# A change to a kernel

A Trainium2 kernel in raw Bass. Each change is traced through the code before it is run; then its result is given, and at the end why.

## The inputs

From the reference program:

~~~python
D_MODEL = 1024
BATCH = 1
SEQ = 512
DEPTH = 1
SSD_EXPAND = 2
D_INNER = SSD_EXPAND * D_MODEL
SSD_HEAD_DIM = 64
SSD_HEADS = D_INNER // SSD_HEAD_DIM
SSD_GROUPS = 8
SSD_STATE = 128
SSD_CONV = 5
SSD_CHUNK = 128
CONV_DIM = D_INNER + 2 * SSD_GROUPS * SSD_STATE
ATTN_HEAD_DIM = 64
ATTN_Q_HEADS = D_MODEL // ATTN_HEAD_DIM
ATTN_KV_HEADS = 4
ATTN_WIDTH = ATTN_Q_HEADS * ATTN_HEAD_DIM
KV_WIDTH = ATTN_KV_HEADS * ATTN_HEAD_DIM
WINDOW = 128
BLOCK = 128
N_BUCKETS = 32
MAX_DISTANCE = 128
D_FF = 4 * D_MODEL
EPS = 1e-6
IN_SPLITS = (D_INNER, CONV_DIM, 2 * SSD_HEADS, ATTN_WIDTH, KV_WIDTH, KV_WIDTH, 2 * D_MODEL)
N_IN = sum(IN_SPLITS)
N_MEM = 256
MIX_WIDTH = D_MODEL
M_HEADS = 4
M_WIDTH = MIX_WIDTH // 2
M_DV = M_WIDTH // M_HEADS
M_DK = M_DV // 2
CONV_K = 4
CHUNK = 64
F_BIAS_LO = 3.0
F_BIAS_HI = 6.0
A_HEADS = 4
A_DV = 128
A_WIDTH = A_HEADS * A_DV
Q_LORA = 256
KV_LORA = 128
NOPE_DIM = 128
ROPE_DIM = 64
A_QK = NOPE_DIM + ROPE_DIM
ROPE_THETA = 10000.0
X_HEADS = 4
def setup_inputs(seed=0):
    out = dict(first_inputs(seed))
    for name, value in second_inputs(seed + 1).items():
        if name != "x":
            out[name + "_2"] = value
    return out
def setup_inputs(seed=0):
    import zlib
    import numpy as np
    out = dict(_drawn_inputs(seed))
    spreads = {}
    factors = {'d_skip': 2.787,
     'attn_sink': 8.0,
     'norm_mix_g_2': 4.614,
     'conv_b_2': 7.895,
     'b_igate_2': 64.0,
     'm_out_g_2': 8.0,
     'cq_norm_g_2': 8.0,
     'ckv_norm_g_2': 6.325,
     'qk_norm_q_2': 8.0,
     'qk_norm_k_2': 8.0,
     'a_out_g_2': 7.409,
     'norm_x_g_2': 8.0,
     'norm_mem_g_2': 8.0,
     'xq_norm_g_2': 8.0,
     'xk_norm_g_2': 8.0,
     'norm_ffn_g_2': 4.51}
    for name, (base, spread) in spreads.items():
        noise = np.random.default_rng([zlib.crc32(name.encode()), seed]).standard_normal(out[name].shape)
        drawn = base * np.exp(spread * noise) if base else spread * noise
        out[name] = __import__('jax').numpy.asarray(drawn.astype(out[name].dtype))
    for name, factor in factors.items():
        out[name] = (out[name] * factor).astype(out[name].dtype)
    return out
~~~

## The kernel

This version passes the check below. Parts that the changes do not touch are left out, as marked.

~~~python
from contextlib import ExitStack
import numpy as np
import concourse.bass as bass
from concourse import mybir
F32 = mybir.dt.float32
F32R = mybir.dt.float32r
I32 = mybir.dt.int32
ALU = mybir.AluOpType
ACT = mybir.ActivationFunctionType
AX = mybir.AxisListType
P = 128
S = 512
# ... lines 13 to 28 left out
BUCKETS, WINDOW = 32, 128
# ... lines 30 to 37 left out
def build_program(nc, io, out):
    ctx = ExitStack()
    with ctx:
# ... lines 41 to 48 left out
        w_hi = sb("w_hi", [P, 2, 2048], F32R)
        w_lo = sb("w_lo", [P, 2, 2048], F32R)
# ... lines 51 to 54 left out
        banks = [ctx.enter_context(nc.psum_tensor(f"bank{i}", [P, 512], F32)) for i in range(8)]
# ... lines 56 to 75 left out
        def A(off, n):
            return arena[:, off:off + n]
# ... lines 78 to 173 left out
        class Linear:
            made = []
            panels = blocks = 0
            def __init__(self, n, kb, w, offs, src):
                self.n, self.kb, self.w, self.offs, self.src = n, kb, w, offs, src
                self.parts = 1
                self.p0, self.b0, self.nb = Linear.panels, Linear.blocks, len(offs)
                Linear.panels += n
                Linear.blocks += n * len(offs)
# ... lines 183 to 207 left out
        L_ssd_out = tall(io["w_ssd_out"][0], 0, D)
        L_attn, L_gate_attn = [], []
        def gate_panel(b):
            return Linear(1, DB, P, [0], column_panels(w_in, GATE0 + D + b * P, 1, P))
        for g in range(KV_HEADS):
            L_attn.append((Linear(1, DB, 256, [0, 128], column_panels(w_in, Q0 + g * 256, 1)),
                           pair(K0 + g * 64, V0 + g * 64, 64)))
            Linear.blocks += 1
            if g:
                L_gate_attn.append(gate_panel(g - 1))
        for b in range(KV_HEADS - 1, DB):
            L_gate_attn.append(gate_panel(b))
        L_attn_out = full(io["w_attn_out"][0], D)
        L_o = full(io["w_o"][0], D)
        def mlp_linears(w1, w2):
            w1v = rows_of(w1)
            out = []
            for half in range(2):
                out.append((Linear(8, DB, 256, [0, 128], column_panels(w1v, half * 2048, 8)),
                            tall(w2, half * 16, D)))
            return out
        L_mlp = [mlp_linears(io["w_mlp_in"][0], io["w_mlp_out"][0])]
        L_if = Linear(1, DB, 132, [0, 4], lambda i: w_in2[:, :, IF0:IF0 + 132])
        L_m = [Linear(2, DB, 256, [0, 128], column_panels(w_in2, c0, 2)) for c0 in (0, 512, 1024)]
        L_qm = Linear(1, 4, 64, [], lambda i: io["wq_m_2"][0].rearrange("h p e -> p h e"))
        L_km = Linear(1, 4, 64, [], lambda i: io["wk_m_2"][0].rearrange("h p e -> p h e"))
        for L in (L_qm, L_km):
            L.nb = 4
            Linear.blocks += 4
        L_km.b0 = L_qm.b0 + 4
        L_cq = Linear(1, DB, 256, [0, 128], lambda i: w_in2[:, :, CQ0:CQ0 + 256])
        L_ckv = Linear(1, DB, 256, [64, 128], lambda i: w_in2[:, :, IN2 - 256:IN2])
        uq_offs = [o for h in range(A_HEADS) for o in (A_QK * h, A_QK * h + 64)]
        L_uq = Linear(1, 2, 768, uq_offs, lambda i: rows_of(io["w_uq_2"][0]))
        L_ukv = Linear(1, 1, 1024, [128 * j for j in range(8)], lambda i: rows_of(io["w_ukv_2"][0]))
        L_out2 = full(io["w_out_2"][0], D)
        L_kvx = full(io["wkv_x_2"][0], D)
        L_qx = full(io["wq_x_2"][0], 512)
        wo_x = rows_of(io["wo_x_2"][0])
        L_ox = Linear(2, 4, 512, [0, 128, 256, 384], column_panels(wo_x, 0, 2, 512))
        L_mlp.append(mlp_linears(io["w_ff1_2"][0], io["w_ff2_2"][0]))
        raw_landed = [sem("raw_landed0"), sem("raw_landed1")]
        split_hi = sem("split_hi")
        split_ready = sem("split_ready")
        acc_ready = sem("acc_ready")
        acc_free = sem("acc_free")
        const_loaded = sem("const_loaded")
        const_made = sem("const_made")
        stage_done = sem("stage_done")
        x_loaded = sem("x_loaded")
        load_done = sem("load_done")
        out_stored = sem("out_stored")
        bias_stored = sem("bias_stored")
        mem_saved, mem_loaded, mem_hi, mem_lo = sem("mem_saved"), sem("mem_loaded"), sem("mem_hi"), sem("mem_lo")
        bias_loaded = [sem(f"bias_loaded{r}") for r in range(REP)]
        dve_steps = sem("dve_steps")
        def landed_at(panel):
            return 16 * sum(L.parts * len([i for i in range(L.n) if L.p0 + i <= panel and (panel - L.p0 - i) % 2 == 0])
                            for L in Linear.made)
        def last_block(panel):
            for L in Linear.made:
                if L.p0 <= panel < L.p0 + L.n:
                    if L in (L_uq, L_ukv):
                        return L_uq.b0 + 16
                    return L.b0 + (panel - L.p0 + 1) * L.nb
            raise ValueError(panel)
        stage_at = {}
        def stage_end(eng, name):
            n = stage_at.get(name, 0) + 1
            stage_at[name] = n
            eng.drain().then_inc(stage_done, 1)
            eng.wait_ge(stage_done, 3 * n)
        steps = {"dve": 0}
        def dve_link(ins):
            steps["dve"] += 1
            ins.then_inc(dve_steps, 1)
            nc.vector.wait_ge(dve_steps, steps["dve"])
        def counted(semaphore, before):
            return lambda k: (semaphore, before + k + 1)
        def pe_panel(pe, L, i, j0, X, koff=0, ntok=S, only=None, ready=None, ks=None):
# ... lines 288 to 293 stand in the diff
            for j, off in enumerate(L.offs):
                if only is not None and j != only:
                    continue
                blk = L.b0 + i * L.nb + j
                bank = banks[(L.b0 + j0 * L.nb + j) % 4]
                if (not isinstance(blk, int) or blk >= 4) and ks[0] == 0:
                    pe.wait_ge(acc_free, blk - 3)
                for k in ks:
                    c = k * L.w + off
                    wh, wl = w_hi[:, slot, c:c + P], w_lo[:, slot, c:c + P]
                    if ready and j == j0 == 0:
                        pe.wait_ge(*ready(k))
                    for n, (a, b) in enumerate(((wh, xh), (wh, xl), (wl, xh))):
                        mm = pe.matmul(bank[:, 0:ntok], a, b[:, koff + k, 0:ntok],
# ... lines 308 to 313 stand in the diff
            pe.wait_ge(split_ready, L.p0 + i + 1)
            for j in range(T // 2):
                if only is not None and j != only:
                    continue
                blk = L.b0 + i * L.nb + j
                pe.wait_ge(acc_free, blk - 3)
                for t in range(2):
                    tok = slice((2 * j + t) * P, (2 * j + t + 1) * P)
                    for k in range(L.kb):
                        wh, wl = (w[:, slot, k * L.w:(k + 1) * L.w] for w in (w_hi, w_lo))
                        for n, (a, b) in enumerate(((xh, wh), (xl, wh), (xh, wl))):
                            mm = pe.matmul(banks[blk % 4][:, t * L.w:(t + 1) * L.w], a[:, k, tok], b,
                                           start=(k == 0 and n == 0), stop=(k == L.kb - 1 and n == 2))
                mm.then_inc(acc_ready, 1)
        def pe_linear(pe, L, X, koff=0, ntok=S, ready=None):
# ... lines 329 to 337 stand in the diff
        def acc(L, b, p0=0, p1=P, n=S):
            return banks[(L.b0 + b) % 4][p0:p1, 0:n]
        warmed = sem("warmed")
        preloads = {"n": 0}
        def preload(act, func):
            if preloads["n"]:
                act.wait_ge(warmed, preloads["n"])
            preloads["n"] += 1
            act.activation(warm[:], one[:], func).then_inc(warmed, 1)
        h_x = (h_hi, h_lo)
        a_x = (a_hi, a_lo)
        a_upper_x = (a_hi[:, 8:16, :], a_lo[:, 8:16, :])
        tp_ready, tp_hi, tp_free = sem("tp_ready"), sem("tp_hi"), sem("tp_free")
        tp_n = {"pe": 0, "act": 0, "dve": 0}
        def pe_to_features(pe, src, tiles, nb, ring=banks[4:8], ready=None, first=0):
            for b in range(first, nb):
                if ready:
                    pe.wait_ge(*ready(b))
                n = tp_n["pe"]
                tp_n["pe"] += 1
                if b >= len(ring):
                    pe.wait_ge(tp_free, n + 1 - len(ring))
                for t in range(tiles):
                    mm = pe.transpose(ring[b % len(ring)][:, t * P:(t + 1) * P], src[:, t, b * P:(b + 1) * P], ident[:])
                mm.then_inc(tp_ready, 1)
        def act_to_features(act, dst, d0, nb, gain, tiles, ring=banks[4:8]):
            for b in range(nb):
                n = tp_n["act"]
                tp_n["act"] += 1
                act.wait_ge(tp_ready, n + 1)
                scale = gain(b) if gain else 1.0
                act.activation(dst[0][:, d0 + b, 0:tiles * P], ring[b % len(ring)][:, 0:tiles * P], ACT.Copy,
                               scale=scale).then_inc(tp_hi, 1)
        def dve_to_features(dve, dst, d0, nb, gain, tiles, ring=banks[4:8]):
            for b in range(nb):
                n = tp_n["dve"]
                tp_n["dve"] += 1
                dve.wait_ge(tp_hi, n + 1)
                src = ring[b % len(ring)][:, 0:tiles * P]
                hi = dst[0][:, d0 + b, 0:tiles * P].bitcast(F32)
                lo = dst[1][:, d0 + b, 0:tiles * P]
                if gain:
                    ins = dve.scalar_tensor_tensor(lo, src, gain(b), hi, ALU.mult, ALU.subtract)
                else:
                    ins = dve.tensor_tensor(lo, src, hi, ALU.subtract)
                ins.then_inc(tp_free, 1)
        rs_sum, rs_var, rs_sqrt, rs_x = sem("rs_sum"), sem("rs_var"), sem("rs_sqrt"), sem("rs_x")
        rs_n = {"act": 0, "dve": 0}
        rsx_n = {"pe": 0, "dve": 0}
        ss, var, rstd = small[:, 0:16], small[:, 16:32], small[:, 32:48]
        def act_row_stats(act, pieces, n, landed=None):
            c = rs_n["act"]
            rs_n["act"] += 1
            for i, (src, scratch) in enumerate(pieces):
                if landed:
                    act.wait_ge(landed[i], 16)
                act.activation(scratch, src, ACT.Square, accum_out=ss[:, i:i + 1])
            act.drain().then_inc(rs_sum, 1)
            act.wait_ge(rs_var, c + 1)
            act.activation(rstd[:, 0:n], var[:, 0:n], ACT.Sqrt).then_inc(rs_sqrt, 1)
        def dve_row_stats(dve, n, width, per=1):
            c = rs_n["dve"]
            rs_n["dve"] += 1
            dve.wait_ge(rs_sum, c + 1)
            src = ss[:, 0:n]
            if per > 1:
                dve_link(dve.tensor_reduce(var[:, 0:n], ss[:, 0:n * per].rearrange("p (n k) -> p n k", k=per), AX.X, ALU.add))
                src = var[:, 0:n]
            dve.tensor_scalar(var[:, 0:n], src, 1.0 / width, EPS, ALU.mult, ALU.add).then_inc(rs_var, 1)
            dve.wait_ge(rs_sqrt, c + 1)
            dve_link(dve.reciprocal(rstd[:, 0:n], rstd[:, 0:n]))
        def gain_of(name):
            return lambda b: colv(name, b)
        YA = A(4096, 4096).rearrange("p (b s) -> p b s", b=8)
        eps_col = small[:, 64:65]
        nx_sq, nx_acc, nx_sum, nx_root, nx_hi, nx_lo, nx_add = (sem(f"nx_{k}") for k in ("sq", "acc", "sum", "root", "hi", "lo", "add"))
        NSQ, NACC, NROOT = [A(8192, 512), A(8704, 512)], A(9216, 512), A(9728, 512)
        nx_diag, nx_row, nx_post = sem("nx_diag"), sem("nx_row"), sem("nx_post")
        nstat, NROW = small[:, 104:104 + T], banks[5]
        NORM_AT = {"pre_mlp": 0, "mix2": DB, "norm_x": 2 * DB, "ffn": 3 * DB}
# ... lines 418 to 470 left out
        def unscaled_act(act, gain, ready, dst=h_x, slow=False):
            for b in range(DB):
                act.wait_ge(*ready(b))
# ... lines 474 to 491 left out
        def residual_dve(dve, L, dst, gain):
            for b in range(DB + 1):
                if b < DB:
                    dve.wait_ge(acc_ready, L.b0 + b + 1)
# ... lines 496 to 525 left out
        def start_pe(pe):
            pe.wait_ge(x_scaled, T)
            for b in range(DB + 1):
                if b < DB:
                    pe_to_features(pe, XIN, T, b + 1, first=b)
                if b:
                    pe_panel(pe, L_dt, 0, 0, h_x, ready=counted(tp_free, 0), ks=range(b - 1, b))
# ... lines 533 to 566 left out
        def act_evac(act, L, dst):
            for b in range(L.n * L.nb):
                act.wait_ge(acc_ready, L.b0 + b + 1)
# ... lines 570 to 582 left out
        def dt_stage_pe(pe):
# ... lines 584 to 593 left out
            for n, m in enumerate((m_le[:], m_ge[:], m_gt[:].bitcast(F32), m_lt[:].bitcast(F32))):
# ... lines 595 to 597 left out
        def dt_stage_act(act):
            act.wait_ge(acc_ready, L_dt.b0 + 1)
# ... lines 600 to 677 left out
        def conv_center_act(act, g, b):
            L, j = ssd_block(L_ssd[g], b)
            cb = conv_column(g, b)
            act.wait_ge(acc_ready, L.b0 + j + 1)
# ... lines 682 to 699 left out
        def conv_act(act, g, b):
# ... lines 701 to 705 left out
            else:
                act.wait_ge(acc_ready, L.b0 + j + 1)
# ... lines 708 to 722 left out
        def tok_act(act, g):
            x_ = XTOK[g % 2]
            dsts = (btok, x_[:, :, 0:128], x_[:, :, 128:256])
            for n, (b, bank) in enumerate(TOK):
# ... lines 727 to 759 left out
        def chunk_scores_pe(pe, g, c):
# ... lines 761 to 766 left out
            if g < FAST:
                pairs = [(m[:], DECAYS[u % 2][2 * d + i]) for d, m in enumerate((m_gt, m_lt)) for i in range(2)]
            else:
                pairs = [(m_gt[:].bitcast(F32), RF), (m_lt[:].bitcast(F32), RB)]
            for i, (m, decay) in enumerate(pairs):
# ... lines 772 to 810 left out
        def chunk_masks_pool(pool, g, c):
# ... lines 812 to 817 left out
            for d, m in enumerate((m_le, m_ge)):
# ... lines 819 to 822 left out
        for g in range(GROUPS):
            p = L_ssd[g][2].p0
            for c, k in enumerate((2, 3, 4, 4)):
# ... lines 826 to 874 left out
        def gate_act(act, L, b, dst, c0):
            act.wait_ge(acc_ready, L.b0 + b + 1)
# ... lines 877 to 883 left out
        def ssd_block_pe(pe, g, b):
            if g < GROUPS:
                L, j = ssd_block(L_ssd[g], b)
                (pe_panel if b < 4 else pe_panel_tokens)(pe, L, 0, 0, h_x, only=j)
            else:
                pe_panel(pe, L_gate_ssd, b // 2, b // 2, h_x, only=b % 2)
# ... lines 890 to 993 left out
        def ssd_out_dve(dve):
# ... lines 995 to 1000 left out
            for b in range(DB):
                dve.wait_ge(acc_ready, L_ssd_out.b0 + b + 1)
# ... lines 1003 to 1009 left out
        def unit_memory(off, n=512):
            return [A(off + i * n, n) for i in range(4)], [A(off + (4 + i) * n, n) for i in range(2)]
# ... lines 1012 to 1014 left out
        def attn_pe(pe, units, mem, hooks=None):
            n0 = at_base["pe"]
            at_base["pe"] += len(units)
            def scores(u):
# ... lines 1019 to 1024 left out
                for i, (qT, kT) in enumerate(w["q"]):
                    mm = pe.matmul(score_bank[n % 2][:, 0:w["n"]], qT, kT, start=(i == 0), stop=(i == len(w["q"]) - 1))
                mm.then_inc(at_s, 1)
            def turn(u):
# ... lines 1029 to 1032 left out
                nb = units[u]["n"] // P
                for j in range(nb):
                    mm = pe.transpose(turn_bank[:, j * P:(j + 1) * P], mem[0][n % 4][:, j * P:(j + 1) * P], ident[:])
                mm.then_inc(at_t, 1)
            def weigh(u):
# ... lines 1038 to 1044 left out
                nb = w["n"] // P
                dv = w["v"][0].shape[-1]
                for j in range(nb):
                    mm = pe.matmul(value_bank[:, 0:dv], mem[1][n % 2][:, j * P:(j + 1) * P], w["v"][j], start=(j == 0), stop=(j == nb - 1))
# ... lines 1049 to 1057 left out
        def attn_act(act, units, mem, hooks=None):
            n0 = at_base["act"]
            at_base["act"] += len(units)
            def probs(u):
# ... lines 1062 to 1065 left out
                L = mem[0][n % 4][:, 0:w["n"] + (w["sink"] is not None)]
# ... lines 1067 to 1080 left out
        def attn_dve(dve, units, mem):
            n0 = at_base["dve"]
            at_base["dve"] += len(units)
            def logits(u):
# ... lines 1085 to 1087 left out
                if w["loaded"] is not None:
# ... lines 1089 to 1093 left out
                if w["sink"] is not None:
# ... lines 1095 to 1142 left out
        def window_units():
            units = []
            for g in range(KV_HEADS):
                for r in range(REP):
                    h = g * REP + r
                    p0 = 64 * (r % 2)
                    for n in range(T):
                        k0, k1 = max(0, n - 1) * P, min(T, n + 2) * P
                        j0 = k0 - (n - 1) * P
                        units.append(dict(
                            q=[(QT[g % 2][p0:p0 + 64, r // 2, n * P:(n + 1) * P], KT[g % 2][p0:p0 + 64, k0:k1])],
                            n=k1 - k0, bias=BIAS[:, r, j0:j0 + k1 - k0], scale=HD ** -0.5, low=colv("neg_sink", h), sink=colv("neg_sink", h),
                            v=[VTOK[g % 2][:, kb, :] for kb in range(k0 // P, k1 // P)],
# ... lines 1156 to 1161 left out
        def window_v_pe(pe, g):
# ... lines 1163 to 1166 left out
            mm.then_inc(acc_ready, 1)
        def window_pe(pe):
# ... lines 1169 to 1172 left out
            def parts(u, L, b=0):
                for n in range(DB // PART):
                    hooks[u + n] = [lambda n=n: pe_panel(pe, L, 0, 0, h_x, only=b, ks=range(n * PART, (n + 1) * PART))]
# ... lines 1176 to 1187 left out
            pe_panel(pe, L_gate_attn[DB - 1], 0, 0, h_x)
        def window_q_act(act, g, b):
            L = L_attn[g][0]
            act.wait_ge(acc_ready, L.b0 + b + 1)
            act.activation(QT[g % 2][:, b, :], acc(L, b), ACT.Copy).then_inc(acc_free, 1)
        def window_kv_act(act, g):
            L = L_attn[g][1]
            act.wait_ge(acc_ready, L.b0 + 1)
# ... lines 1196 to 1198 left out
        def window_v_act(act, g):
            L = L_attn[g][1]
            act.wait_ge(acc_ready, L.b0 + 2)
# ... lines 1202 to 1241 left out
        def mix_pe(pe):
            pe_linear(pe, L_attn_out, a_x, ready=counted(tp_free, tp_n["pe"] - DB))
            for i in range(L_o.n):
                pe_panel(pe, L_o, i, i, a_x, koff=8, ready=counted(mix_lo, 0))
# ... lines 1246 to 1254 left out
        def mix_act(act):
# ... lines 1256 to 1261 left out
            for b in range(DB):
                act.wait_ge(acc_ready, L_o.b0 + b + 1)
# ... lines 1264 to 1267 left out
        def mix_dve(dve):
# ... lines 1269 to 1272 left out
            for b in range(DB):
                dve.wait_ge(acc_ready, L_attn_out.b0 + b + 1)
# ... lines 1275 to 1290 left out
        def mlp_pe(pe, k):
            for half in range(2):
# ... lines 1293 to 1295 left out
                else:
                    pe_panel(pe, L1, 0, 0, h_x, ready=normed(("pre_mlp", "ffn")[k]))
                    root_sum_pe(pe)
                    pe_panel(pe, L1, 1, 1, h_x)
                    root_row_pe(pe)
                    with pe.Fori(0, L1.n // 2 - 1) as i:
                        for j in range(2):
                            pe_panel(pe, L1, i * 2 + (2 + j), j, h_x)
                pe_linear(pe, L2, a_x, ready=counted(ml_lo, 32 * k + 16 * half))
            if k == 0:
                root_pe(pe)
        def mlp_act(act, k):
            for half in range(2):
# ... lines 1309 to 1312 left out
                if half:
                    act.wait_ge(acc_ready, L_mlp[k][0][1].b0 + 8)
                for b in range(16):
                    act.wait_ge(acc_ready, L1.b0 + b + 1)
# ... lines 1317 to 1330 left out
        def mlp_dve(dve, k):
            for half in range(2):
# ... lines 1333 to 1337 left out
                if half:
                    dve.wait_ge(acc_ready, L_mlp[k][0][1].b0 + 8)
# ... lines 1340 to 1346 left out
                if half or k:
                    to = YA if k == 0 else xT
                    for b in range(8):
                        dve.wait_ge(acc_ready, L2.b0 + b + 1)
# ... lines 1351 to 1383 left out
        def mlstm_conv_dve(dve):
            L = L_m[0]
            for b in range(4):
                dst = RING[b % 2]
                dve.wait_ge(acc_ready, L.b0 + b + 1)
# ... lines 1389 to 1408 left out
        def vo_act(act):
            for L in L_m[1:]:
                if L is L_m[2]:
                    act.wait_ge(ml["dve"], 3)
                    act.activation(ROW[4], ROW[5], ACT.Exp, scale=-1.0).then_inc(ml["act"], 1)
                for i in range(L.n):
                    for j in range(L.nb):
                        b = i * L.nb + j
                        act.wait_ge(acc_ready, L.b0 + b + 1)
                        for t in range(2):
                            src, row = acc(L, b)[:, t * L.w:(t + 1) * L.w], 2 * j + t
                            scale = nstat[:, row:row + 1]
                            if L is L_m[1]:
# ... lines 1422 to 1426 left out
        def mlstm_pe(pe):
            pe_linear(pe, L_if, h_x, ready=normed("mix2"))
            root_sum_pe(pe)
            pe_panel(pe, L_m[0], 0, 0, h_x)
            root_row_pe(pe)
            pe_panel(pe, L_m[0], 1, 1, h_x)
            for L in L_m[1:]:
                for i in range(L.n):
                    pe_panel_tokens(pe, L, i, i, h_x)
                    if L is L_m[2] and i == 0:
# ... lines 1437 to 1444 left out
            for L in (L_qm, L_km):
                slot = L.p0 % 2
                pe.wait_ge(split_ready, L.p0 + 1)
                for h in range(4):
                    blk = L.b0 + h
                    pe.wait_ge(acc_free, blk - 3)
                    c = (h // 2) * 128
                    for n, (a, b) in enumerate(((w_hi, a_hi), (w_hi, a_lo), (w_lo, a_hi))):
                        mm = pe.matmul(banks[blk % 4][:], a[:, slot, c:c + P], b[:, h, :], start=(n == 0), stop=(n == 2))
                    mm.then_inc(acc_ready, 1)
# ... lines 1455 to 1475 left out
            for b in range(2):
# ... lines 1477 to 1479 left out
                pe_panel(pe, L_cq, 0, 0, h_x, only=b)
# ... lines 1481 to 1485 left out
        def mlstm_arg_dve(dve, h):
            dve.wait_ge(ml["bc"], h + 1)
            blocks = "p (t f) -> p t f"
            dve.tensor_tensor(MDIAG[h % 2].rearrange(blocks, t=T), banks[7][:].rearrange(blocks, t=T),
# ... lines 1490 to 1531 left out
        def mlstm_dve(dve):
# ... lines 1533 to 1535 left out
            for b, (row, bias) in enumerate(((i_, "ib"), (f_, "fb"))):
                dve.wait_ge(acc_ready, L_if.b0 + b + 1)
# ... lines 1538 to 1561 left out
            for L, dst in ((L_qm, QM), (L_km, KM)):
                for h in range(4):
                    dve.wait_ge(acc_ready, L.b0 + h + 1)
# ... lines 1565 to 1660 left out
        def latent_units():
            units = []
            for h in range(A_HEADS):
                for n in range(T):
                    nk = (n + 1) * P
                    sl = slice(n * P, (n + 1) * P)
                    units.append(dict(q=[(QN[:, h, sl], KN[:, h, 0:nk]), (QR[RR, h, sl], KR[RR, 0:nk])], n=nk,
                                      bias=cmask[:, (3 - n) * P:S], scale=A_QK ** -0.5, low=3e38, sink=None, loaded=None,
                                      v=[VL[:, h, kb, :] for kb in range(n + 1)], out=OA[:, n, h * P:(h + 1) * P],
# ... lines 1670 to 1672 left out
        def sums_pe(pe, col, squares, p0=0, tiles=T):
            for t in range(tiles):
                for i, sq in enumerate(squares):
# ... lines 1676 to 1689 left out
        def scale_dve(dve, n, outs, p0=0, tiles=T):
# ... lines 1691 to 1708 left out
        def latent_pe(pe):
            pe.wait_ge(la["sq"], 2)
            sums_pe(pe, 0, [SQ4[:, 0, :], SQ4[:, 1, :]])
            pe_panel(pe, L_ckv, 0, 0, h_x, only=0, ks=range(0, 4))
            rows_pe(pe, 0)
            pe_panel(pe, L_ckv, 0, 0, h_x, only=0, ks=range(4, DB))
            pe_panel(pe, L_ckv, 0, 0, h_x, only=1)
            pe.wait_ge(sp_lo, 6)
            pe.wait_ge(split_ready, L_uq.p0 + 1)
# ... lines 1718 to 1739 left out
            for i in range(4, len(LATENT_BLOCKS)):
                if i == 8:
                    pe.wait_ge(sp_lo, 7)
                    pe.wait_ge(split_ready, L_ukv.p0 + 1)
# ... lines 1744 to 1754 left out
            for b in range(4):
                pe_panel(pe, L_out2, b // 2, b // 2, a_x, only=b % 2, ks=range(0, 4))
# ... lines 1757 to 1761 left out
        def latent_block(pe, i):
            kind, h = LATENT_BLOCKS[i]
            blk = L_uq.b0 + i
            pe.wait_ge(acc_free, blk - 3)
            if kind in ("qn", "qr"):
                L, k0, off = L_uq, 8, uq_offs[2 * h + (kind == "qr")]
            else:
                L, k0, off = L_ukv, 10, 256 * h + 128 * (kind == "v")
            for k in range(L.kb):
                c = k * L.w + off
                wh, wl = w_hi[:, L.p0 % 2, c:c + P], w_lo[:, L.p0 % 2, c:c + P]
                for n, (a, b) in enumerate(((wh, a_hi), (wh, a_lo), (wl, a_hi))):
                    mm = pe.matmul(banks[blk % 4][:], a, b[:, k0 + k, :], start=(k == 0 and n == 0), stop=(k == L.kb - 1 and n == 2))
            mm.then_inc(acc_ready, 1)
# ... lines 1776 to 1780 left out
        def latent_square_act(act, i, L, b, src, p0=0):
            act.wait_ge(acc_free, L.b0 + b + 1)
            act.activation(SQ4[p0:P, i, :], src, ACT.Square).then_inc(la["sq"], 1)
        def latent_act(act):
# ... lines 1785 to 1798 left out
            for i, (kind, h) in enumerate(LATENT_BLOCKS):
# ... lines 1800 to 1807 left out
                act.wait_ge(acc_ready, L_uq.b0 + i + 1)
# ... lines 1809 to 1821 left out
        def latent_in_dve(dve, L, b, dst, p0=0):
            dve.wait_ge(acc_ready, L.b0 + b + 1)
            dve.tensor_tensor(dst, acc(L, b, p0, P), RROW[p0:P], ALU.mult).then_inc(acc_free, 1)
        def latent_dve(dve):
# ... lines 1826 to 1840 left out
            for i, (kind, h) in enumerate(LATENT_BLOCKS):
                bank = banks[(L_uq.b0 + i) % 4]
                if kind == "v":
                    dve.wait_ge(acc_ready, L_uq.b0 + i + 1)
# ... lines 1845 to 1867 left out
        def rope_pool(pool):
            pool.wait_ge(split_ready, L_out2.p0 + 2)
# ... lines 1870 to 1878 left out
        def memory_pool(pool):
            memory = MEMB.rearrange("p (b s) -> p b s", b=DB)
            pool.wait_ge(mem_loaded, 16)
            pool.wait_ge(acc_ready, L_ckv.b0 + 2)
# ... lines 1883 to 1909 left out
        def cross_units():
            return [dict(q=[(XQ[:, h, n * P:(n + 1) * P], XK[:, h, :])], n=N_MEM, bias=cmask[:, 0:N_MEM], scale=X_HD ** -0.5, low=3e38,
                         sink=None, loaded=None, v=[XV[:, kb, h * P:(h + 1) * P] for kb in range(X_TILES)], out=XO[:, n, h * P:(h + 1) * P])
                    for h in range(X_HEADS) for n in range(T)]
        def cross_pe(pe):
            for b in range(4):
                pe_panel(pe, L_out2, b // 2, b // 2, a_x, only=b % 2, ks=range(4, DB), ready=counted(tp_free, tp_n["pe"] - 4 - 4))
            for i in range(2, L_out2.n):
                pe_panel(pe, L_out2, i, i, a_x)
            pe.wait_ge(mem_lo, 1)
            for i in range(L_kvx.n):
                pe_panel(pe, L_kvx, i, i, h_x, ntok=N_MEM)
# ... lines 1922 to 1925 left out
            pe_linear(pe, L_qx, a_upper_x, ready=normed("norm_x"))
# ... lines 1927 to 1940 left out
            for i, (_, tiles) in enumerate(CROSS_ITEMS):
# ... lines 1942 to 1946 left out
        def kvx_act(act, b):
            act.wait_ge(acc_ready, L_kvx.b0 + b + 1)
# ... lines 1949 to 1971 left out
        def cross_dve(dve):
            residual_dve(dve, L_out2, a_upper_x, "norm_x")
            dve.wait_ge(acc_free, L_qx.b0)
            for h in range(X_HEADS):
                dve.wait_ge(acc_ready, L_qx.b0 + h + 1)
# ... lines 1977 to 1998 left out
        def _(sp):
            cols_sync(sp, first_cols, first_cols_loaded)
            for L in Linear.made:
                if L is L_ssd[0][1]:
                    wide_sync(sp)
                    cols_sync(sp, later_cols, const_loaded)
                def load(i, j0):
                    idx = L.p0 + i
                    slot = (L.p0 + j0) % 2
                    if not isinstance(idx, int) or idx >= 2:
                        sp.wait_ge(split_ready, idx - 1)
                    dst = raw[:, slot, 0:L.kb * L.w].rearrange("p (k n) -> p k n", k=L.kb)
                    if L.parts == 1:
                        sp.dma_start(dst, L.src(i)).then_inc(raw_landed[slot], 16)
                    else:
                        for half, src in enumerate(L.src(i)):
                            n = L.w // 2
                            sp.dma_start(dst[:, :, half * n:(half + 1) * n], src).then_inc(raw_landed[slot], 16)
                if L.n >= 4 and L.p0 >= 2:
                    with sp.Fori(0, L.n // 2) as i:
# ... lines 2019 to 2024 left out
        def _(pool):
# ... lines 2026 to 2040 left out
            def beside(panel):
# ... lines 2042 to 2047 left out
                for n, first in enumerate((L_mlp[0][0][0], L_if)):
                    if panel == first.p0 + 2:
                        post_pool(pool, n)
            def split(idx, slot, size, landed, free):
                if isinstance(idx, int):
                    beside(idx)
                pool.wait_ge(raw_landed[slot], landed)
                if free is not None:
                    pool.wait_ge(acc_ready, free)
                w = raw[:, slot, 0:size]
                hi, lo = w_hi[:, slot, 0:size], w_lo[:, slot, 0:size]
                pool.tensor_tensor(hi, w, one[:].broadcast_to([P, size]), ALU.mult).then_inc(split_hi, 1)
                pool.wait_ge(split_hi, idx + 1)
                pool.tensor_tensor(lo, w, hi.bitcast(F32), ALU.subtract).then_inc(split_ready, 1)
            for L in Linear.made:
                size = L.kb * L.w
                def split_panel(i):
                    idx = L.p0 + i
                    split(idx, idx % 2, size, landed_at(idx), last_block(idx - 2) if idx >= 2 else None)
                if L.n >= 6:
# ... lines 2068 to 2070 left out
                    with pool.Fori(0, (L.n - 2) // 2) as q:
                        for j in range(2):
                            i = q * 2 + (2 + j)
                            slot = (L.p0 + j) % 2
                            landed = q * 16 + landed_at(L.p0 + 2 + j)
                            split(i + L.p0, slot, size, landed, q * 2 * L.nb + (L.b0 + (j + 1) * L.nb))
# ... lines 2077 to 2160 left out
def constants():
    rel = np.arange(512) - 256
    n = np.abs(rel)
    nb = BUCKETS // 2
    exact = nb // 2
    far = np.log(np.maximum(n, 1).astype(np.float32) / np.float32(exact)) / np.float32(np.log(WINDOW / exact)) * np.float32(nb - exact)
    large = np.minimum(exact + far.astype(np.int32), nb - 1)
    bucket = np.where(rel > 0, nb, 0) + np.where(n < exact, n, large)
# ... lines 2169 to 2185 left out
~~~

## The check

Each version is built for the chip and then run in the instruction-level simulator with its race detector on. The run must end, and the outputs must be finite and agree with the reference within bounds. A version can fail by a data race, a semaphore race, a deadlock, NaN or inf, wrong values, a read of memory that it has not written, or a refusal by the build. The simulator fills memory that was never written with NaN and refuses most reads of bytes that still belong to an earlier tile. The race detector takes semaphore waits and drains, with what follows from them, as order. Queue order serves between TensorE's matmuls and transposes, except in the row-tile case below; on another engine it does not order a compute instruction's write after an earlier compute instruction's read, whatever the distance. It also counts as data races, when nothing orders them, two engines on one PSUM bank and 32-partition quadrant, reads included; two matmuls from different row tiles of one tiling mode into one bank and quadrant; and two Pool instructions in which different Q7 cores both read or both write the same 16 partitions, the cores being counted from each operand's start partition. A wait on an engine's compute instruction covers its earlier compute instructions. Most reads of SBUF or PSUM bytes last written under another tensor's name are refused, padding included.

## Change 1, to the kernel above

~~~diff
--- before.py
+++ after.py
@@ -288,6 +288,10 @@
             xh, xl = X
             idx = L.p0 + i
             slot = (L.p0 + j0) % 2
+            if ready and only is None and ks is None and j0 == 0 and isinstance(i, int):
+                pe.wait_ge(split_ready, idx + 1)
+                pe_panel_by_rows(pe, L, i, X, koff, ntok, ready)
+                return
             ks = ks or range(L.kb)
             if ks[0] == 0:
                 pe.wait_ge(split_ready, idx + 1)
@@ -308,6 +312,23 @@
                                        start=(k == 0 and n == 0), stop=(k == L.kb - 1 and n == 2))
                 if ks[-1] == L.kb - 1:
                     mm.then_inc(acc_ready, 1)
+        def pe_panel_by_rows(pe, L, i, X, koff, ntok, ready):
+            xh, xl = X
+            blocks = range(L.b0 + i * L.nb, L.b0 + (i + 1) * L.nb)
+            slot = (L.p0 + i) % 2
+            for blk in blocks:
+                if blk >= 4:
+                    pe.wait_ge(acc_free, blk - 3)
+            for k in range(L.kb):
+                pe.wait_ge(*ready(k))
+                for blk, off in zip(blocks, L.offs):
+                    c = k * L.w + off
+                    wh, wl = w_hi[:, slot, c:c + P], w_lo[:, slot, c:c + P]
+                    for n, (a, b) in enumerate(((wh, xh), (wh, xl), (wl, xh))):
+                        mm = pe.matmul(banks[blk % 4][:, 0:ntok], a, b[:, koff + k, 0:ntok],
+                                       start=(k == 0 and n == 0), stop=(k == L.kb - 1 and n == 2))
+                    if k == L.kb - 1:
+                        mm.then_inc(acc_ready, 1)
         def pe_panel_tokens(pe, L, i, j0, X, only=None):
             xh, xl = X
             slot = (L.p0 + j0) % 2
@@ -329,9 +350,12 @@
             body = 4 // L.nb if L.nb < 4 else 1
             body = max(body, 2)
             if L.n > body and L.n % body == 0:
-                with pe.Fori(0, L.n // body) as i:
+                peeled = body if ready and L.nb == 2 else 0
+                for i in range(peeled):
+                    pe_panel(pe, L, i, i, X, koff, ntok, ready=ready)
+                with pe.Fori(0, (L.n - peeled) // body) as i:
                     for j in range(body):
-                        pe_panel(pe, L, i * body + j, j, X, koff, ntok, ready=ready)
+                        pe_panel(pe, L, i * body + (peeled + j), j, X, koff, ntok, ready=None if peeled else ready)
             else:
                 for i in range(L.n):
                     pe_panel(pe, L, i, i, X, koff, ntok, ready=ready)
~~~

### Trace

**1. The diff, hunk by hunk.**
- Hunk 1: `pe_panel` gets an early exit, taken when `ready` is given, `only` and `ks` are None, `j0 == 0` and `i` is a Python int. It waits `split_ready >= idx + 1` and calls the new routine.
- Hunk 2: `pe_panel_by_rows` waits `acc_free` for every block of the panel, then runs k outermost and blocks inside. It touches banks `blk % 4`, `w_hi`/`w_lo` at `slot`, the moving operand X, and increments `acc_ready`.
- Hunk 3: `pe_linear` peels the first two panels when `ready` is given and `nb == 2`; the loop covers the rest with `ready=None`.

**2. Which callers take the new branch.** `start_pe` passes `ks`, the gates pass `only` or no `ready`, and the first four blocks of L_out2 pass `only`; none of these enter. Entering are `L_o` at i=0, mlp `L1` at (0,0), `L_if` and `L_qx` through `pe_linear`, and the first panel of `L_attn_out`. `L_ox` enters too if its hidden call gives `ready`. In each printed caller i equals j0, so j0 == 0 means i == 0. The `L_ssd_out` call is hidden. The mlp `L2` (tall; its evacuations count 8 blocks over D) goes through `Fori` if it has one block per panel: there `i * body + (0 + j)` is a register expression, the `isinstance` test is false, and the old path remains.

**3. Slot and bank mapping in the new routine.** At i=0 `slot = (L.p0 + i) % 2` equals `(L.p0 + j0) % 2`. The old bank is `(L.b0 + j0*nb + j) % 4`, which is `(b0 + j) % 4`; the new one is `blk % 4` with `blk = b0 + j`. They agree, and `acc` reads `(L.b0 + b) % 4`. For L_if, `zip` pairs two blocks with offsets 0 and 4: columns k·132+4 to k·132+132, inside the 132-wide row. The matmul operands are the same slices as before, so legality is unchanged.

**4. Do interleaved accumulation groups destroy each other?** With nb=2 the banks are b0%4 and (b0+1)%4; with nb=4 all four are distinct. The Trainium skill's PSUM page says `first_mm` clears only the bank it writes, and that is what governs groups open together. Each block has `start` at k=0,n=0 and `stop` at k=kb-1,n=2, in its own bank. Per block the order of its additions is the same as before, so the values are too.

**5. Does an early wait on `acc_free` deadlock?** The new routine waits for all blocks before the first matmul. For block b0+j the threshold is b0+j-3, which needs the frees of blocks up to b0+j-4. With j at most 3 that is at most b0-1, never a block of this panel.
- L_o: b0+1 needs `acc_free >= b0-2`, that is `L_attn_out` blocks 0 to 5 freed. `mix_dve` evacuates these on their own `acc_ready`, all issued earlier on PE.
- mlp L1 after L_o: blocks 0 to 5 of L_o. The old block 0 already waited for all eight `normed` features before PE did anything else, so those features come without help from L1.
- L_qx after L_kvx: L_kvx blocks 0 to 5, freed by `kvx_act`, whose tail is not printed. `dve.wait_ge(acc_free, L_qx.b0)` stands before DVE reads the first L_qx block, so all the L_kvx frees must come without an evacuation of L_qx.
- L_ox: the highest threshold is b0, every earlier block freed. The last of them are L_qx blocks, needed by the cross attention that precedes L_ox.
No wait depends on its own successor.

**6. Does block b0+1 reach a bank too early?** Formerly its first matmul followed all eight `ready(k)` waits; now it follows `ready(0)` only. Bank (b0+1)%4 was last used by block b0-3, and `acc_free >= b0-2` counts that block. The uncounted traffic that is printed uses other banks: `ring=banks[4:8]`, `NROW = banks[5]`, `banks[7]`. Uses of banks 0 to 3 in omitted lines cannot be seen; the printed code gives none. So the evacuating reader is ordered before the new write.

**7. Could `acc_free` be met by a different increment now?** Its thresholds are unchanged. The wait for b0+1 now precedes `acc_ready` of b0, so b0's free cannot help meet it. That narrows the possible increments.

**8. Are the operands written before they are read?** At each k, `pe.wait_ge(*ready(k))` precedes both blocks' matmuls on `xh` and `xl` at `koff + k`. The old code placed the wait only under j == 0, and the second block followed on PE. L_o keeps koff=8 through the call. The weight slot is covered by `split_ready >= idx + 1`, before the call.

**9. Can Pool overwrite the weight slot too soon?** `split` of panel idx waits `acc_ready >= last_block(idx-2)`. In the new routine block b0 increments at its last k, then b0+1 after its own last matmul. The count reaches b0+nb only on the final matmul; the skill's tensor page says MATMULs complete in program order. The threshold thus still covers every read of the slot, and each block's evacuation threshold covers its own last matmul.

**10. The peeled loop.** For a linear with n=4 and nb=2, body=2 and peeled=2. Panel 0 goes by rows; panel 1 has j0=1, so it takes the old path, and `j == j0 == 0` adds no wait. Its features were all waited for at panel 0. Then `Fori(0, 1)` runs panels 2 and 3: slot (p0+j)%2 equals (p0+2+j)%2, and bank (b0+2j+block)%4 equals that of blk = b0+4+2j+block. With n=8 the loop has three trips, the last on panels 6 and 7. The expression `i * 2 + (2 + j)` already stands in `mlp_pe`. Block waits in the loop are issued because `blk` is not an int, or is at least 4. Dropping `ready` there removes only repeated waits on counts already reached.

**11. One-trip loop.** Whether `Fori(0, 1)` has special treatment is not printed. If it yields an int, `ready=None` keeps it on the old path and the arithmetic holds; if a register, it is the mlp form.

**12. Weighing.** No fault follows from the printed lines. The riskiest new access is the early first write of bank (b0+1)%4 after `ready(0)`; `pe.wait_ge(acc_free, blk - 3)` ahead of the k loop closes it. The remaining doubt lies in hidden users of banks 0 to 3 and the single-trip loop. The forecast is that the version will pass.

Verdict before the run: it passes the check (chance of passing: 88 in 100).

### Result

The version passed the check. It also gave the right result on a Trainium2 chip.

## Why change 1 passed

A near version deadlocked:

~~~text
DeadlockException: Deadlock detected!
simulate(): machine quiescent with 56 timeline(s) still parked — deadlock:
  core 0 I-1658: parked on SemWait { wait: SyncWait { sync_type: semaphore, id: 126, ant_name: Some("tp_ready"), wait_mode: sem_ge_imm, wait_value: Some(3), wait_reg: None }, receive_overhead_ns: 8 }
  core 0 I-3802: parked on SemWait { wait: SyncWait { sync_type: semaphore, id: 127, ant_name: Some("tp_hi"), wait_mode: sem_ge_imm, wait_value: Some(3), wait_reg: None }, receive_overhead_ns: 7 }
[cut]
~~~

From that version to this one:

~~~diff
--- before.py
+++ after.py
@@ -289,10 +289,11 @@
             idx = L.p0 + i
             slot = (L.p0 + j0) % 2
+            if ready and only is None and ks is None and j0 == 0 and isinstance(i, int):
+                pe.wait_ge(split_ready, idx + 1)
+                pe_panel_by_rows(pe, L, i, X, koff, ntok, ready)
+                return
             ks = ks or range(L.kb)
             if ks[0] == 0:
                 pe.wait_ge(split_ready, idx + 1)
-            if ready and only is None and j0 == 0 and isinstance(i, int):
-                pe_panel_by_rows(pe, L, i, X, koff, ntok, ready)
-                return
             for j, off in enumerate(L.offs):
                 if only is not None and j != only:
~~~

The easiest place to break is `start_pe`, which feeds `L_dt` a row at a time: each pass but the first and the last issues `pe_to_features(pe, XIN, T, b + 1, first=b)` and then `pe_panel` with `ready=counted(tp_free, 0)` and `ks=range(b - 1, b)`. The new routine ignores `ks` and waits `ready(k)` for every k in `range(L.kb)`. The term `ks is None` in the new condition keeps this caller on the old path.

The near version tested `ready`, `only`, `j0` and `isinstance(i, int)`, but not `ks`. At b=1 PE has issued the transposes of blocks 0 and 1 only, so `tp_ready` reaches 2. Rows 0 and 1 need `tp_free` 1 and 2; row 2 needs 3, which requires the third transpose, queued behind this wait on PE. The message fits: one timeline parked on `tp_ready` with `wait_value: Some(3)`, another on `tp_hi` with 3. The PE wait is in the cut part, so it is likely the `tp_free` one. The rule comes from the code: a wait must not need an increment that follows it on the same queue.

Elsewhere, `pe.wait_ge(acc_free, blk - 3)` for all blocks of a panel needs only earlier panels' frees, and each block keeps its own bank. The Trainium skill's PSUM page says `first_mm` clears only the bank written, so interleaved groups are safe.

The trace in hindsight. The forecast was right. Step 2 decided it with "`start_pe` passes `ks`", though it did not spell out that entering the branch there would deadlock at row 2.

Step 2 is false in "In each printed caller i equals j0": `mlp_pe` calls `pe_panel(pe, L1, i * 2 + (2 + j), j, h_x)`, and the loop in `pe_linear` also passes a different j0. The mlp call has no `ready`, and the other is excluded by `isinstance` or by `ready=None`, so the conclusion stands.

Steps 2, 5 and 6 leaned on left-out lines: the `L_ox` call, the tail of `kvx_act`, and hidden users of banks 0 to 3. The pass answers those, and any single-trip `Fori` of step 11, for this build.

To carry over. When a new path through a shared helper ignores one of its arguments, list the callers that pass that argument and check that the condition excludes them; a caller that interleaves its own producers will otherwise wait for work queued behind it.
